# A change to a kernel

A Trainium2 kernel in Tile. Each change is traced through the code before it is run; then its result is given, and at the end why.

## The inputs

From the reference program:

~~~python
D_MODEL = 1024
BATCH = 1
SEQ = 2048
DEPTH = 1
DEC_BATCH = 8
DEC_SEQ = 4
PAST_LEN = 8192
PAGE_SIZE = 128
HEAD_DIM = 64
N_HEADS = 8
N_KV_HEADS = 2
GROUP = N_HEADS // N_KV_HEADS
ATTN_DIM = N_HEADS * HEAD_DIM
KV_DIM = N_KV_HEADS * HEAD_DIM
WINDOW = 128
BLOCK = WINDOW
ROPE_THETA = 500000.0
ROPE_DIM = HEAD_DIM // 4
CONV_DIM = D_MODEL // 2
CONV_WIDTH = 31
FFN_DIM = -(-8 * D_MODEL // (3 * 256)) * 256
RMS_EPS = 1e-6
LN_EPS = 1e-5
NEG_INF = -1e30
IN_SIZES = (ATTN_DIM, KV_DIM, KV_DIM, CONV_DIM, CONV_DIM, D_MODEL, D_MODEL)
IN_COLS = sum(IN_SIZES)
IN_SPLITS = tuple(int(s) for s in np.cumsum(IN_SIZES)[:-1])
kernel_name = "hybrid_conformer_conv_swa_sink_decoder_step"
_first_inputs = setup_inputs
_narrow_inputs = setup_inputs
~~~

The reference program's inputs, by name, type and shape:

~~~text
x_prompt: float32 [1, 2048, 1024]
x_sample: float32 [8, 4, 1024]
state_k_win: float32 [1, 8, 128, 2, 64]
state_v_win: float32 [1, 8, 128, 2, 64]
state_conv: float32 [1, 8, 30, 512]
c_prompt: float32 [1, 1024]
c_sample: float32 [8, 1024]
norm1_g: float32 [1, 1024]
norm2_g: float32 [1, 1024]
w_ada: float32 [1, 1024, 6144]
b_ada: float32 [1, 6144]
w_in: float32 [1, 1024, 3840]
sinks: float32 [1, 8]
w_attn_o: float32 [1, 512, 1024]
conv_w: float32 [1, 31, 512]
conv_b: float32 [1, 512]
conv_ln_g: float32 [1, 512]
conv_ln_b: float32 [1, 512]
w_conv_o: float32 [1, 512, 1024]
w_out: float32 [1, 1024, 1024]
w_ffn_in: float32 [1, 1024, 5632]
w_ffn_out: float32 [1, 2816, 1024]
final_norm_g: float32 [1024]
~~~

## The kernel

This version passes the check below. Parts that the changes do not touch are left out, as marked.

~~~python
from contextlib import ExitStack
import numpy as np
import concourse.bass as bass
import concourse.tile as tile
from concourse import mybir
from concourse._compat import with_exitstack
F32 = mybir.dt.float32
F32R = mybir.dt.float32r
AF = mybir.ActivationFunctionType
ALU = mybir.AluOpType
AX = mybir.AxisListType
D = 1024
T = 2048
NB_S = 8
S_LEN = 4
NS = NB_S * S_LEN
PAST = 8192
HD = 64
WIN = 128
CD = 512
CW = 31
FF = 2816
KD = D // 128
KC = CD // 128
KF = FF // 128
RMS_EPS = 1e-6
LN_EPS = 1e-5
NEG = -1e30
Q0, K0, V0, GA0, GB0, TA0, TC0 = 0, 512, 640, 768, 1280, 1792, 2816
GROUPS = [
# ... lines 31 to 33 left out
SLOT = 1056
VROWS = [("b_ada", 48), ("norm1_g", 8), ("norm2_g", 8), ("conv_b", 4), ("conv_ln_g", 4), ("conv_ln_b", 4)]
def host_constants():
    f = np.float32
    inv = (f(500000.0) ** (-np.arange(0, 16, 2, dtype=f) / f(16))).astype(f)
    pos = np.concatenate([np.arange(T, dtype=f), np.tile(PAST + np.arange(S_LEN, dtype=f), NB_S)]).astype(f)
# ... lines 40 to 66 left out
class Timed:
    def __init__(self, eng, cost):
        self.eng, self.cost, self.t = eng, cost, 0.0
    def __getattr__(self, name):
        f = getattr(self.eng, name)
        def call(*args, **kw):
            self.t += self.cost(name, args, kw)
            return f(*args, **kw)
        return call
def free_size(ap):
    n = 1
    for d in ap.shape[1:]:
        n *= d
    return n
def dve_cost(name, args, kw):
    n = free_size(kw["in_"] if name == "tensor_reduce" else kw["out"] if "out" in kw else args[0])
    if name == "memset":
        return n / 0.96 / 2
    if name == "reciprocal":
        n *= 8
    if name == "scalar_tensor_tensor":
        n += 65
    return (n + 60) / 0.96
def pe_cost(name, args, kw):
    if name == "transpose":
        return 109.0
    rhs = args[2]
    n = free_size(rhs)
    if rhs.dtype == F32:
        return 4 * max(n, 128) / 2.4
    return max(n, 256) / 2.4 + 2.6
class Builder:
    def __init__(self, ctx, tc, a, o):
        self.tc, self.nc, self.a, self.o = tc, tc.nc, a, o
        self.V = Timed(self.nc.vector, dve_cost)
        self.T = Timed(self.nc.tensor, pe_cost)
        P = bass.MemoryType.PSUM
        self.big = ctx.enter_context(tc.tile_pool(name="big", bufs=30))
        self.tmpp = ctx.enter_context(tc.tile_pool(name="tmpp", bufs=11))
        self.wrp = ctx.enter_context(tc.tile_pool(name="wrp", bufs=3))
        self.wpp = ctx.enter_context(tc.tile_pool(name="wpp", bufs=4))
        self.const = ctx.enter_context(tc.tile_pool(name="const", bufs=1))
        self.small = ctx.enter_context(tc.tile_pool(name="small", bufs=2))
        self.pmm = ctx.enter_context(tc.tile_pool(name="pmm", bufs=4, space=P))
        self.pss = ctx.enter_context(tc.tile_pool(name="pss", bufs=2, space=P))
        self.ptt = ctx.enter_context(tc.tile_pool(name="ptt", bufs=2, space=P))
        self.xT_d = [[self.dram(f"xT{g}_{f}", (128, GROUPS[g]["w"])) for f in range(KD)] for g in range(2)]
        self.gate_d = [[self.dram(f"gate{g}_{m}", (128, GROUPS[g]["w"])) for m in range(16)] for g in range(2)]
        self.tasks = []
# ... lines 116 to 118 left out
        self.bg = []
        self.plan = []
        self.raws, self.units = [], []
    def dram(self, name, shape):
        return self.nc.dram_tensor(name, shape, F32, kind="Internal").ap()
    def slot(self, name, w=SLOT, dt=F32):
        return self.big.tile([128, w], dt, tag="s", name=name)
    def tmp(self, name, w=512, dt=F32):
        return self.tmpp.tile([128, w], dt, tag="tmp", name=name)
    def mm(self):
        return self.pmm.tile([128, 512], F32, tag="mm", name="mm")
    def ps(self):
        return self.pss.tile([128, 512], F32, tag="ps", name="ps")
    def pt(self):
        return self.ptt.tile([128, 512], F32, tag="pt", name="pt")
    def add_unit(self, key, fill):
        self.plan.append((key, fill))
    def w_dma(self):
        i = len(self.raws)
        if i < self.n_boot:
            raw = self.slot("wr0", 1024)
        else:
            raw = self.wrp.tile([128, 1024], F32, tag="wr", name="wr")
        self.plan[i][1](raw)
        self.raws.append(raw)
    def w_conv(self):
        i = len(self.units)
        raw = self.raws[i]
        hi = self.wpp.tile([128, 1024], F32R, tag="wh", name="wh")
        lo = self.wpp.tile([128, 1024], F32R, tag="wl", name="wl")
        self.nc.scalar.activation(out=hi, in_=raw, func=AF.Copy)
        eng = self.V if i < self.n_boot else self.nc.gpsimd
        eng.tensor_tensor(out=lo, in0=raw, in1=hi.bitcast(F32), op=ALU.subtract)
        self.raws[i] = None
        self.units.append((hi, lo))
    NBUF = 4
    def w_prefetch(self):
        n = len(self.plan)
        while True:
            if len(self.raws) < min(n, max(self.n_raw, len(self.units) + 3)):
                self.w_dma()
            elif len(self.units) < min(n, self.done + self.NBUF) and len(self.units) < len(self.raws):
                self.w_conv()
            else:
                return
    def w_next(self, key):
        i = self.used
        assert self.plan[i][0] == key, (self.plan[i][0], key)
        self.used += 1
        self.w_prefetch()
        u = self.units[i]
        self.units[i] = None
        return u
    def w_done(self, n=1):
        self.done += n
        self.w_prefetch()
    def build_plan(self):
        nc, a = self.nc, self.a
        def cols(w, c0):
            def fill(raw):
                nc.sync.dma_start(out=raw.rearrange("p (k m) -> p k m", k=8),
                                  in_=w[:, c0:c0 + 128].rearrange("(k p) m -> p k m", p=128))
            return fill
        def qcols(j):
            def fill(raw):
                r = raw.rearrange("p (k m) -> p k m", k=8)
                for s, h in ((0, j), (1, 4 + j)):
                    nc.sync.dma_start(out=r[:, :, s * 64:s * 64 + 64],
                                      in_=a["w_in"][:, h * 64:h * 64 + 64].rearrange("(k p) m -> p k m", p=128))
            return fill
        def half(w, c0):
            def fill(raw):
                nc.sync.dma_start(out=raw.rearrange("p (k m) -> p k m", k=4),
                                  in_=w[:, c0:c0 + 256].rearrange("(k p) m -> p k m", p=128))
            return fill
        def ahalf(c0):
            def fill(raw):
                r = raw.rearrange("p (k m) -> p k m", k=4)
                for s in range(2):
                    nc.sync.dma_start(out=r[s * 64:s * 64 + 64],
                                      in_=a["w_attn_o"][s * 256:s * 256 + 256, c0:c0 + 256].rearrange("(j d) m -> d j m", d=64))
            return fill
        def rows(w, r0):
            def fill(raw):
                nc.sync.dma_start(out=raw, in_=w[r0:r0 + 128, :])
            return fill
        def ada(q, u):
            def fill(raw):
                nc.sync.dma_start(out=raw.rearrange("p (k m) -> p k m", k=2),
                                  in_=a["w_ada"][u * 256:u * 256 + 256, q * 512:q * 512 + 512].rearrange("(k p) m -> p k m", p=128))
            return fill
        w_in, ffi, ffo = a["w_in"], a["w_ffn_in"], a["w_ffn_out"]
        late = [(q, u) for q in range(4, 12) for u in range(4)]
        def add_in(key):
            fills = {"gb": lambda i: cols(w_in, GB0 + i * 128), "ga": lambda i: cols(w_in, GA0 + i * 128),
                     "k": lambda i: cols(w_in, K0), "v": lambda i: cols(w_in, V0), "q": qcols,
                     "gate": lambda i: cols(w_in, TA0 + i * 128)}
            self.add_unit(key, fills[key[0]](key[2]))
        order = self.in_order(0)
        for q in (2, 0):
            for u in range(4):
                self.add_unit(("ada", q, u), ada(q, u))
        for key in order[:2]:
            add_in(key)
        for q in (3, 1):
            for u in range(4):
                self.add_unit(("ada", q, u), ada(q, u))
        for key in order[2:4]:
            add_in(key)
        self.n_boot = len(self.plan)
        for g in range(2):
            for n, key in enumerate(self.in_order(g)):
                if g == 1 or n >= 4:
                    add_in(key)
                if g == 0 and n >= 4:
                    q, u = late.pop(0)
                    self.add_unit(("ada", q, u), ada(q, u))
            for m in range(4):
                self.add_unit(("ao", g, m), ahalf(m * 256))
                while late and g == 0 and (m < 3 or late):
                    q, u = late.pop(0)
                    self.add_unit(("ada", q, u), ada(q, u))
                    if m < 3 and len(late) % 2 == 0:
                        break
            for m in range(4):
                self.add_unit(("co", g, m), half(a["w_conv_o"], m * 256))
            for m in range(8):
                self.add_unit(("wo", g, m), cols(a["w_out"], m * 128))
            for key in self.ffn_order():
                if key[0] == "G1":
                    f = key[1]
                    self.add_unit(("fg", g, f), cols(ffi, f * 128))
                    self.add_unit(("fu", g, f), cols(ffi, FF + f * 128))
                else:
                    for f in (2 * key[1], 2 * key[1] + 1):
                        self.add_unit(("fo", g, f), rows(ffo, f * 128))
        self.used = self.done = self.n_raw = 0
    def in_order(self, g):
        out = []
        for i in (0, 1):
            out += [("gb", g, i), ("ga", g, i)]
        out += [("k", g, 0), ("v", g, 0)] + [("q", g, j) for j in range(4)]
        for i in (2, 3):
            out += [("gb", g, i), ("ga", g, i)]
        return out + [("gate", g, m) for m in range(16)]
    def ffn_order(self):
        out = [("G1", 0), ("G1", 1)]
        for p in range(1, KF // 2):
            out += [("G1", 2 * p), ("G2", p - 1), ("G1", 2 * p + 1)]
        return out + [("G2", KF // 2 - 1)]
    def step(self, gens, i=0):
        try:
            return next(gens[i])
        except StopIteration:
            gens.pop(i)
            return 1
    def pump(self, slack=2500):
        if self.tasks and self.T.t >= self.task_t:
            self.task_t = max(self.task_t, self.T.t - 3000) + self.task_dt
            self.step(self.tasks)
        self.V.t = max(self.V.t, self.T.t - 4000)
        i = 0
        while i < len(self.soon):
            if self.step(self.soon, i) is None:
                i += 1
        i = 0
        while i < len(self.bg) and self.V.t < self.T.t + slack:
            if self.step(self.bg, i) is None:
                i += 1
    def drain(self, tasks=True):
        while (tasks and self.tasks) or self.bg:
            if tasks and self.tasks:
                self.step(self.tasks)
            i = 0
            while i < len(self.bg):
                if self.step(self.bg, i) is None:
                    i += 1
        self.V.t = self.T.t
    def run(self, gen):
        for _ in gen:
            pass
    def gemm(self, ps, cw, terms, hi_first=False):
        n = len(terms)
        mms = []
        for wh, wl, xh, xl in terms:
            mms += [(0, wh, xh), (1, wh, xl), (0, wl, xh)]
        if hi_first:
            mms.sort(key=lambda t: t[0])
        for i, (_, w, x) in enumerate(mms):
            self.T.matmul(ps[:, :cw], w, x, start=(i == 0), stop=(i == 3 * n - 1))
    def gemm_tile(self, unit, act, c0, cw, nk=8, mo=0, hi_first=False):
        wh = unit[0].rearrange("p (k m) -> p k m", k=nk)
        wl = unit[1].rearrange("p (k m) -> p k m", k=nk)
        ps = self.mm()
        s = slice(mo * 128, mo * 128 + 128)
        self.gemm(ps, cw, [(wh[:, k, s], wl[:, k, s], act[k][0][:, c0:c0 + cw], act[k][1][:, c0:c0 + cw]) for k in range(nk)],
                  hi_first)
        return ps
    def gemm_group(self, keys, act, g, evac, hi_first=False, ready=None):
        units = [self.w_next(k) for k in keys]
        evs = [evac(k) for k in keys]
        chunks = GROUPS[g]["chunks"]
        for n, (c0, cw) in enumerate(chunks):
            while ready is not None and ready() < c0 + cw:
                self.step(self.bg)
            for u, ev in zip(units, evs):
                ps = self.gemm_tile(u, act, c0, cw, hi_first=hi_first)
                ev(ps, c0, cw)
                self.pump()
                if n == len(chunks) - 1:
                    self.w_done()
    def sample_cols(self, g, c0, cw):
        if g == 1 and c0 + cw == GROUPS[1]["w"]:
            return cw - NS, True
        return cw, False
    def bview(self, ap):
        return ap.rearrange("p (b t) -> p b t", t=S_LEN)
    def bvec(self, m, f):
        return m[:, f, 1:9].unsqueeze(2).to_broadcast([128, NB_S, S_LEN])
    def params(self):
        nc, a = self.nc, self.a
        c = self.const
        crow = self.slot("crow", 1024)
        nc.sync.dma_start(out=crow[0:1], in_=a["c_prompt"])
        nc.sync.dma_start(out=crow[1:9], in_=a["c_sample"])
        self.ident = c.tile([128, 128], F32, name="ident")
        nc.sync.dma_start(out=self.ident, in_=a["ident"])
        self.ones = c.tile([128, 128], F32, name="ones")
        self.V.memset(self.ones, 1.0)
        self.mean_d = c.tile([128, 1], F32, name="mean_d")
        self.V.memset(self.mean_d, 1.0 / D)
        self.mean_c = c.tile([128, 1], F32, name="mean_c")
        self.V.memset(self.mean_c, 1.0 / CD)
        self.mhalf = c.tile([128, 1], F32, name="mhalf")
        self.V.memset(self.mhalf, -0.5)
        ps = self.pt()
        for k in range(KD):
            self.T.transpose(ps[:, k * 9:k * 9 + 9], crow[:9, k * 128:k * 128 + 128], self.ident[:9, :9])
        cT = c.tile([128, KD, 9], F32, name="cT")
        nc.scalar.activation(out=cT.rearrange("p k b -> p (k b)"), in_=ps[:, :72], func=AF.Silu)
        self.cs2 = c.tile([128, KD, 18], F32R, name="cs2")
        self.V.tensor_copy(self.cs2[:, :, :9], cT)
        self.V.tensor_tensor(out=self.cs2[:, :, 9:], in0=cT, in1=self.cs2[:, :, :9].bitcast(F32), op=ALU.subtract)
        self.mods = {n: c.tile([128, KD, 9], F32, name=f"mod_{n}") for n in self.MODN}
    def params_vec(self):
        nc, a, c = self.nc, self.a, self.const
        rows = self.slot("vrows", 128)
        r0 = 0
        self.vec = c.tile([128, 76], F32, name="vec")
        self.voff = {}
        for name, n in VROWS:
            nc.sync.dma_start(out=rows[r0:r0 + n], in_=a[name].rearrange("o (n p) -> (o n) p", p=128))
            self.voff[name] = r0
            r0 += n
        ps = self.pt()
        self.T.transpose(ps[:, :r0], rows[:r0, :], self.ident[:r0, :r0])
        self.V.tensor_copy(self.vec, ps[:, :r0])
    def params2(self):
        nc, a, c = self.nc, self.a, self.const
        self.cw = c.tile([128, KC, CW], F32, name="cw")
        wr = self.slot("cwr", CD)
        nc.sync.dma_start(out=wr[:CW], in_=a["conv_w"][0])
        ps = self.pt()
        for i in range(KC):
            self.T.transpose(ps[:, i * CW:(i + 1) * CW], wr[:CW, i * 128:i * 128 + 128], self.ident[:CW, :CW])
        self.V.tensor_copy(self.cw.rearrange("p i w -> p (i w)"), ps[:, :KC * CW])
        self.sink = c.tile([128, 8], F32, name="sink")
        nc.sync.dma_start(out=self.sink, in_=a["sinks"][0].partition_broadcast(128))
        self.mask = c.tile([128, 256], F32, name="mask")
        nc.sync.dma_start(out=self.mask, in_=a["mask"][0])
        self.sink_s = c.tile([128, 2], F32, name="sink_s")
        for v in range(2):
            for j in range(4):
                nc.sync.dma_start(out=self.sink_s[j * 32:j * 32 + 32, v:v + 1],
                                  in_=a["sinks"][0, v * 4 + j:v * 4 + j + 1].partition_broadcast(32))
        self.kg = c.tile([128, 128 + SLOT], F32, name="kg")
        nc.gpsimd.memset(self.kg[:, :128], 0.0)
        self.uh = c.tile([128, KC, CW - 1], F32, name="uh")
        nc.gpsimd.memset(self.uh, 0.0)
        self.us = c.tile([128, KC, NS], F32, name="us")
        self.vz = []
        for i in range(3):
            t = c.tile([128, 2, 3, 64], F32R, name=f"vz{i}")
            nc.gpsimd.memset(t.bitcast(F32), 0.0)
            self.vz.append(t)
    def v(self, name, i):
        r = self.voff[name] + i
        return self.vec[:, r:r + 1]
    MODN = ("B1", "A1", "G1", "B2", "A2", "G2")
    def ada_unit(self, q, u):
        nc = self.nc
        w = self.w_next(("ada", q, u))
        wh, wl = (t.rearrange("p (k m) -> p k m", k=2) for t in w)
        if u == 0:
            self.ada_ps = self.mm()
        ps = self.ada_ps
        for k in range(2):
            c = self.cs2[:, 2 * u + k, :]
            self.T.matmul(ps[:18], c, wh[:, k], start=(u == 0 and k == 0), stop=False)
            self.T.matmul(ps[:18], c, wl[:, k], start=False, stop=(u == 3 and k == 1))
        self.w_done()
        if u == 0:
            self.ada_flush()
        if u < 3:
            return
        row = self.tmp("arow")
        self.V.tensor_copy(row[:18], ps[:18])
        def tail():
            pt = self.pt()
            for i in range(4):
                self.T.transpose(pt[:, i * 18:i * 18 + 18], row[:18, i * 128:i * 128 + 128], self.ident[:18, :18])
            n, f0 = self.MODN[q // 2], (q % 2) * 4
            dst = self.mods[n][:, f0:f0 + 4]
            p3 = pt[:, :72].rearrange("p (f b) -> p f b", f=4)
            r = self.voff["b_ada"] + q * 4
            self.V.tensor_tensor(out=dst, in0=p3[:, :, 9:], in1=self.vec[:, r:r + 4].unsqueeze(2).to_broadcast([128, 4, 9]), op=ALU.add)
            self.V.tensor_tensor(out=dst, in0=p3[:, :, :9], in1=dst, op=ALU.add)
            if n[0] == "A":
                r = self.voff["norm%s_g" % n[1]] + f0
                self.V.scalar_tensor_tensor(out=dst, in0=dst, scalar=1.0, in1=self.vec[:, r:r + 4].unsqueeze(2).to_broadcast([128, 4, 9]),
                                            op0=ALU.add, op1=ALU.mult)
        self.ada_tail = tail
    def ada_flush(self):
        if self.ada_tail is not None:
            self.ada_tail()
            self.ada_tail = None
    def ada_next(self):
        while self.used < len(self.plan) and self.plan[self.used][0][0] == "ada":
            self.ada_unit(*self.plan[self.used][0][1:])
    def tok_tiles(self, g, c0, cw):
        out = []
        c = c0
        while c < c0 + cw:
            w = min(128, c0 + cw - c)
            out.append((c, w))
            c += w
        return out
    def x_cols(self, g, c0, w):
        if c0 >= 1024:
            return self.a["x_sample"].rearrange("b t d -> (b t) d")[c0 - 1024:c0 - 1024 + w]
        t0 = GROUPS[g]["t0"] + c0
        return self.a["x_prompt"][0, t0:t0 + w]
    def x_load(self, g, c0, cw):
        out = []
        for c, w in self.tok_tiles(g, c0, cw):
            xt = self.slot("xt", 1024)
            self.nc.sync.dma_start(out=xt[:w], in_=self.x_cols(g, c, w))
            out.append((c, w, xt))
        return out
    def x_block(self, g, c0, cw, tiles, ss, keep):
        nc = self.nc
        for c, w, xt in tiles:
            for e in range(2):
                junk = self.tmp("junk")
                nc.scalar.activation(out=junk[:w], in_=xt[:w, e * 512:e * 512 + 512], func=AF.Square,
                                     accum_out=ss[:w, e, c // 128:c // 128 + 1])
        nf = min(KD, 512 // cw)
        for n, f0 in enumerate(range(0, KD, nf)):
            ps = self.pt()
            for f in range(f0, f0 + nf):
                for c, w, xt in tiles:
                    o = (f - f0) * cw + c - c0
                    self.T.transpose(ps[:, o:o + w], xt[:w, f * 128:f * 128 + 128], self.ident[:w, :w])
            dst = keep[f0] if keep is not None else self.tmp("xst")[:, :nf * cw]
            if n % 2:
                nc.scalar.activation(out=dst, in_=ps[:, :nf * cw], func=AF.Copy)
            else:
                self.V.tensor_copy(dst, ps[:, :nf * cw])
            for f in range(f0, f0 + nf):
                nc.sync.dma_start(out=self.xT_d[g][f][:, c0:c0 + cw], in_=dst[:, (f - f0) * cw:(f - f0 + 1) * cw])
            if n % 2:
                yield None
    def x_rstd(self, ss, t0, n):
        s = ss[:, 0, t0:t0 + n]
        self.V.tensor_tensor(out=s, in0=s, in1=ss[:, 1, t0:t0 + n], op=ALU.add)
        self.V.tensor_scalar(out=s, in0=s, scalar1=1.0 / D, scalar2=RMS_EPS, op0=ALU.mult, op1=ALU.add)
        self.nc.gpsimd.tensor_tensor(out=s, in0=s, in1=self.mhalf.to_broadcast([128, n]), op=ALU.pow)
    def x_second(self):
        ss = self.ss1
        blocks = [(i * 256, 256) for i in range(4)] + [(1024, NS)]
        tiles = self.x_load(1, *blocks[0])
        yield None
        for i, (c0, cw) in enumerate(blocks):
            nxt = self.x_load(1, *blocks[i + 1]) if i + 1 < len(blocks) else None
            yield from self.x_block(1, c0, cw, tiles, ss, None)
            tiles = nxt
        self.x_rstd(ss, 0, 9)
    def diag(self, r, t0, toks):
        dg = self.tmp("dg")
        full = sum(1 for _, w in toks if w == 128)
        if full:
            self.V.tensor_tensor(out=dg.rearrange("p (t q) -> p t q", q=128)[:, :full],
                                 in0=self.ident.unsqueeze(1).to_broadcast([128, full, 128]),
                                 in1=r[:, t0:t0 + full].unsqueeze(2).to_broadcast([128, full, 128]), op=ALU.mult)
        if full < len(toks):
            w = toks[-1][1]
            o = full * 128
            self.V.tensor_scalar(out=dg[:w, o:o + w], in0=self.ident[:w, :w], scalar1=r[:w, t0 + full:t0 + full + 1],
                                 scalar2=None, op0=ALU.mult)
        return dg
    def diag_bcast(self, dg, toks):
        ps = self.ps()
        full = sum(1 for _, w in toks if w == 128)
        if full:
            self.T.matmul(ps[:, :full * 128], self.ones, dg[:, :full * 128], start=True, stop=True)
        if full < len(toks):
            w = toks[-1][1]
            o = full * 128
            self.T.matmul(ps[:, o:o + w], self.ones[:w, :], dg[:w, o:o + w], start=True, stop=True)
        return ps
    def bcast_rows(self, r, t0, toks):
        return self.diag_bcast(self.diag(r, t0, toks), toks)
    def scaled(self, g, x, rb, A, f, c0, cw):
        pw, smp = self.sample_cols(g, c0, cw)
        t = self.tmp("t")
        self.V.scalar_tensor_tensor(out=t[:, :pw], in0=x[:, :pw], scalar=self.mods[A][:, f, 0:1], in1=rb[:, :pw],
                                    op0=ALU.mult, op1=ALU.mult)
        if smp:
            ts = self.bview(t[:, pw:cw])
            self.V.tensor_tensor(out=t[:, pw:cw], in0=x[:, pw:cw], in1=rb[:, pw:cw], op=ALU.mult)
            self.V.tensor_tensor(out=ts, in0=ts, in1=self.bvec(self.mods[A], f), op=ALU.mult)
            self.V.tensor_tensor(out=ts, in0=ts, in1=self.bvec(self.mods["B" + A[1]], f), op=ALU.add)
        return t
    def modulate(self, g, t, B, f, c0, cw, hi, lo):
        nc = self.nc
        pw, smp = self.sample_cols(g, c0, cw)
# ... lines 545 to 548 left out
        def low():
            self.V.scalar_tensor_tensor(out=lo[:, c0:c0 + pw], in0=t[:, :pw], scalar=bias, in1=hi[:, c0:c0 + pw].bitcast(F32),
                                        op0=ALU.add, op1=ALU.subtract)
            if smp:
                self.V.tensor_tensor(out=lo[:, c0 + pw:c0 + cw], in0=t[:, pw:cw], in1=hi[:, c0 + pw:c0 + cw].bitcast(F32),
                                     op=ALU.subtract)
# ... lines 555 to 557 left out
    def flush_low(self):
        if self.low is not None:
            self.low()
            self.low = None
    def h_chunk(self, g, keep, rb, c0, cw, fs=range(KD)):
        for f in fs:
            if self.h[f] is None:
                self.h[f] = (self.slot("hh", dt=F32R), self.slot("hl", dt=F32R))
            xv = keep[f] if keep is not None else self.x_fetch()
            t = self.scaled(g, xv, rb, "A1", f, c0, cw)
            self.modulate(g, t, "B1", f, c0, cw, *self.h[f])
            yield 0
        self.flush_low()
    def x_fetch(self, n=1):
        while self.x_order and len(self.xs) < 3 + n:
            f, c0, cw = self.x_order.pop(0)
            t = self.tmp("xx")
            self.nc.sync.dma_start(out=t[:, :cw], in_=self.xT_d[1][f][:, c0:c0 + cw])
            self.xs.append(t[:, :cw])
        return self.xs.pop(0) if n else None
    def h_second(self):
        rbs = []
        for c0, cw in GROUPS[1]["chunks"]:
# ... lines 581 to 596 left out
        for i, (c0, cw) in enumerate(GROUPS[1]["chunks"]):
# ... lines 598 to 600 left out
    def in_evac(self, key):
        nc = self.nc
        kind, g, i = key
        W = GROUPS[g]["w"]
        if kind == "gb":
            sg = self.sg = self.slot("sg")
            def evac(ps, c0, cw):
                nc.scalar.activation(out=sg[:, c0:c0 + cw], in_=ps[:, :cw], func=AF.Sigmoid)
# ... lines 609 to 612 left out
            def evac(ps, c0, cw):
                pw, smp = self.sample_cols(g, c0, cw)
                self.V.tensor_tensor(out=u[:, CW - 1 + c0:CW - 1 + c0 + pw], in0=ps[:, :pw], in1=sg[:, c0:c0 + pw], op=ALU.mult)
                if smp:
                    self.V.tensor_tensor(out=self.us[:, i], in0=ps[:, pw:cw], in1=sg[:, c0 + pw:c0 + cw], op=ALU.mult)
        elif kind in "kvq":
# ... lines 619 to 634 left out
            def evac(ps, c0, cw):
                nc.scalar.activation(out=dst[:, c0:c0 + cw], in_=ps[:, :cw], func=AF.Copy)
        else:
            def evac(ps, c0, cw):
                st = self.tmp("gst")
                nc.scalar.activation(out=st[:, :cw], in_=ps[:, :cw], func=AF.Copy)
                nc.sync.dma_start(out=self.gate_d[g][i][:, c0:c0 + cw], in_=st[:, :cw])
        return evac
    def in_done(self, key):
        nc = self.nc
        kind, g, i = key
        W = GROUPS[g]["w"]
# ... lines 647 to 659 left out
    def mixer_in(self, g, skip=0):
        order = self.in_order(g)[skip:]
        if g == 1:
            self.boot_state(g)
            self.tasks += self.finals
            self.task_dt = 4000
            self.gemm_group(order[:3], self.h, g, self.in_evac, True, lambda: self.h_ready)
            for key in order[:3]:
                self.in_done(key)
            order = order[3:]
        for key in order:
            if key[0] == "k":
                while self.tasks:
                    self.step(self.tasks)
                self.task_dt = 4700
            self.gemm_group([key], self.h, g, self.in_evac)
            self.in_done(key)
            if key == ("gate", g, 14):
                self.gate_start(g)
            if g == 0:
                self.ada_next()
        self.h = None
    def boot_state(self, g):
        self.q = []
        self.u = [None] * KC
        self.u_ready = [False] * KC
# ... lines 686 to 692 left out
        def rest():
            yield None
            self.V.tensor_tensor(out=x[:80], in0=x[:80], in1=cos[:80, :W], op=ALU.mult)
            yield None
            self.V.tensor_tensor(out=x[:80], in0=x[:80], in1=sw[:80, :W], op=ALU.add)
            if then is not None:
                yield None
                then()
        self.soon.append(rest())
    def hist_raws(self):
        raws = [self.tmp("hraw") for _ in range(2)]
        for r in range(2):
            self.nc.sync.dma_start(out=raws[r][:120], in_=self.a["state_conv"][0, r * 4:r * 4 + 4].rearrange("b t c -> (b t) c"))
        return raws
    def hist_load(self, raws):
        hist = [self.slot(f"hist{i}", 2 * NB_S * 34).rearrange("p (i b t) -> p i b t", i=2, b=NB_S) for i in range(2)]
        def fill():
            for r in range(2):
                ps = self.pt()
                for i in range(KC):
                    self.T.transpose(ps[:, i * 120:i * 120 + 120], raws[r][:120, i * 128:i * 128 + 128], self.ident[:120, :120])
                for i in range(KC):
                    self.V.tensor_copy(hist[i // 2][:, i % 2, r * 4:r * 4 + 4, :CW - 1],
                                       ps[:, i * 120:i * 120 + 120].rearrange("p (b t) -> p b t", t=CW - 1))
                raws[r] = None
                yield None
            for i in range(KC):
                self.V.tensor_copy(hist[i // 2][:, i % 2, :, CW - 1:], self.bview(self.us[:, i]))
        return hist, fill()
    def conv_state_out(self):
        nc, o = self.nc, self.o
        ps = self.pt()
        for i in range(KC):
            self.T.transpose(ps[:NS, i * 128:i * 128 + 128], self.us[:, i], self.ident)
        st = self.tmp("cst")
        nc.scalar.activation(out=st[:NS], in_=ps[:NS], func=AF.Copy)
        for b in range(NB_S):
            nc.sync.dma_start(out=o["conv_sample"][0, b, CW - 1 - S_LEN:], in_=st[b * S_LEN:(b + 1) * S_LEN])
        nc.sync.dma_start(out=o["conv_sample"][0, :, :CW - 1 - S_LEN], in_=self.a["state_conv"][0, :, S_LEN:])
# ... lines 732 to 778 left out
        self.V.tensor_tensor(out=sm[:, :W], in0=dw[0][:, :W], in1=dw[1][:, :W], op=ALU.add)
# ... lines 780 to 784 left out
        for c0, cw in chunks:
# ... lines 786 to 799 left out
        for c0, cw in chunks:
# ... lines 801 to 814 left out
    def rstd_bcast(self, g, sm, c0, cw, ones, eps):
# ... lines 816 to 819 left out
        vs = self.small.tile([128, 4], F32, tag="vs", name="vs")
# ... lines 821 to 834 left out
    def vz_write(self, z, src, w=128):
        nc = self.nc
        src = src.rearrange("p (v d) -> p v d", v=2)
        nc.scalar.activation(out=z[:w, 0, 0:3:2], in_=src, func=AF.Copy)
        self.V.tensor_tensor(out=z[:w, 1, 0:3:2], in0=src, in1=z[:w, 0, 0:3:2].bitcast(F32), op=ALU.subtract)
    def vz_read(self, z, hl, kv, w=128):
        return z[:w, hl, kv:kv + 2].rearrange("p a d -> p (a d)")
    def v_block(self, g, n, i):
        nc = self.nc
        ps = self.pt()
        self.T.transpose(ps[:, :128], self.vT[:, n * 128:n * 128 + 128], self.ident)
        self.vz_write(self.vz[i], ps[:, :128])
        if g == 1 and n == 7:
            st = self.tmp("vst", 128)
            self.V.tensor_copy(st, ps[:, :128])
            nc.sync.dma_start(out=self.o["v_win_prompt"][0, 0].rearrange("t v d -> t (v d)"), in_=st)
    def attn_scores(self, n, kv, mask):
        nc = self.nc
        r = slice(kv * 64, kv * 64 + 64)
        mx = self.small.tile([128, 4], F32, tag="mx", name="mx")
        es = self.small.tile([128, 4], F32, tag="es", name="es")
        den = self.small.tile([128, 4], F32, tag="den", name="den")
        P = []
# ... lines 858 to 869 left out
        self.V.scalar_tensor_tensor(out=mx, in0=mx, scalar=0.125, in1=sink, op0=ALU.mult, op1=ALU.max)
        self.V.tensor_tensor(out=es, in0=sink, in1=mx, op=ALU.subtract)
        self.V.tensor_scalar(out=mx, in0=mx, scalar1=-1.0, scalar2=None, op0=ALU.mult)
# ... lines 873 to 876 left out
    def attn_normalise(self, st):
        nc = self.nc
        P, den, es = st
        self.V.tensor_tensor(out=den, in0=den, in1=es, op=ALU.add)
        self.V.reciprocal(out=den, in_=den)
        for j in range(4):
            nc.gpsimd.tensor_scalar(out=P[j], in0=P[j], scalar1=den[:, j:j + 1], scalar2=0.0, op0=ALU.mult, op1=ALU.add)
    def attn_transpose(self, st):
        nc = self.nc
        out = []
        for s in range(2):
            ps = self.pt()
            for j in range(4):
                self.T.transpose(ps[:, j * 128:j * 128 + 128], st[0][j][:, s * 128:s * 128 + 128], self.ident)
            hi, lo = self.tmp("pth", dt=F32R), self.tmp("ptl", dt=F32R)
            nc.scalar.activation(out=hi, in_=ps, func=AF.Copy)
            self.V.tensor_tensor(out=lo, in0=ps, in1=hi.bitcast(F32), op=ALU.subtract)
            out.append((hi, lo))
        return out
    def attn_pv(self, o, bi, kv, pt):
        nc = self.nc
        for s, (hi, lo) in enumerate(pt):
            z = self.vz[(bi + s) % 3]
            zh, zl = self.vz_read(z, 0, kv), self.vz_read(z, 1, kv)
            self.T.matmul(o, zh, hi, start=(kv == 0 and s == 0), stop=False)
            self.T.matmul(o, zh, lo, start=False, stop=False)
            self.T.matmul(o, zl, hi, start=False, stop=(kv == 1 and s == 1))
    def attn_gen(self, g):
# ... lines 905 to 913 left out
        def pv_first():
            prev["p1"] = self.attn_transpose(prev.pop("s1"))
            prev["o"] = self.mm()
            self.attn_pv(prev["o"], prev["bi"], 0, prev.pop("p0"))
        def pv_second():
            n, o = prev["n"], prev["o"]
            self.attn_pv(o, prev["bi"], 1, prev.pop("p1"))
            for j in range(4):
                nc.scalar.activation(out=self.q[j][:, n * 128:n * 128 + 128], in_=o[:, j * 128:j * 128 + 128], func=AF.Copy)
# ... lines 923 to 953 left out
        W = GROUPS[g]["w"]
# ... lines 955 to 959 left out
    def sample_attn(self):
# ... lines 961 to 978 left out
        for c0, cw in ((0, 512), (512, 512), (1024, NS)):
            masks.append(self.tmp("smask"))
            nc.sync.dma_start(out=masks[-1][:, :cw], in_=a["smask"][:, c0:c0 + cw])
        for name, src in (("k", self.kg[:, 1152:1184]), ("v", self.vT[:, 1024:1056])):
            ps = self.pt()
            self.T.transpose(ps[:NS, :128], src, self.ident)
            st = self.small.tile([NS, 128], F32, tag=name + "new", name=name + "new", bufs=1)
# ... lines 986 to 993 left out
        for kv in range(2):
            r = slice(kv * 64, kv * 64 + 64)
            sc = self.slot("sc")
            mx = self.small.tile([128, 8], F32, tag="smx", name="smx", bufs=1)
# ... lines 998 to 1048 left out
        yield 0
    def split(self, src, W, name, eng=None):
        nc = self.nc
        hi, lo = self.slot(name + "h", dt=F32R), self.slot(name + "l", dt=F32R)
        nc.scalar.activation(out=hi[:, :W], in_=src[:, :W], func=AF.Copy)
        (eng or nc.vector).tensor_tensor(out=lo[:, :W], in0=src[:, :W], in1=hi[:, :W].bitcast(F32), op=ALU.subtract)
        return hi, lo
    def gate_start(self, g):
        self.gate_order = [(m, c0, cw) for m in range(16) for c0, cw in GROUPS[g]["chunks"]]
        self.gates = []
        self.gate_fill(g, 4)
    def gate_fill(self, g, n):
        while self.gate_order and len(self.gates) < n:
            m, c0, cw = self.gate_order.pop(0)
            t = self.tmp("gl")
            self.nc.sync.dma_start(out=t[:, :cw], in_=self.gate_d[g][m][:, c0:c0 + cw])
            self.gates.append([t[:, :cw], False])
    def gate_next(self, g):
        self.gate_fill(g, 5)
        for e in self.gates[:2]:
            if not e[1]:
                self.nc.scalar.activation(out=e[0], in_=e[0], func=AF.Sigmoid)
                e[1] = True
        return self.gates.pop(0)[0]
# ... lines 1073 to 1118 left out
        def xload(m):
            t = self.slot("x2")
            nc.sync.dma_start(out=t[:, :W], in_=self.xT_d[g][m])
            xl.append(t)
# ... lines 1123 to 1130 left out
            def evac(ps, c0, cw):
                self.residual(g, ps, x2, "G1", m, c0, cw)
                s = slice(c0, c0 + cw)
                if m == 0:
                    nc.scalar.activation(out=self.sq[:, s], in_=x2[:, s], func=AF.Square)
                else:
                    q = self.tmp("sqt")
                    nc.scalar.activation(out=q[:, :cw], in_=x2[:, s], func=AF.Square)
                    self.V.tensor_tensor(out=self.sq[:, s], in0=self.sq[:, s], in1=q[:, :cw], op=ALU.add)
                if m == 7 and c0 == 0:
                    self.bg.append(self.norm2(g))
# ... lines 1142 to 1150 left out
    def residual(self, g, ps, x2, Gn, m, c0, cw):
        nc = self.nc
        pw, smp = self.sample_cols(g, c0, cw)
        xs = x2[:, c0:c0 + pw]
        self.V.scalar_tensor_tensor(out=xs, in0=ps[:, :pw], scalar=self.mods[Gn][:, m, 0:1], in1=xs, op0=ALU.mult, op1=ALU.add)
        if smp:
            t = self.small.tile([128, NS], F32, tag="rs", name="rs")
            self.V.tensor_tensor(out=self.bview(t), in0=self.bview(ps[:, pw:cw]), in1=self.bvec(self.mods[Gn], m), op=ALU.mult)
            self.V.tensor_tensor(out=x2[:, c0 + pw:c0 + cw], in0=x2[:, c0 + pw:c0 + cw], in1=t, op=ALU.add)
    def norm2(self, g):
        chunks = GROUPS[g]["chunks"]
        yield None
        for c0, cw in chunks:
# ... lines 1164 to 1184 left out
        self.sq = None
    def ffn_group(self, fs, g, h, act, hi_first=False):
        nc = self.nc
        sgs = {}
# ... lines 1189 to 1192 left out
                def ev(ps, c0, cw):
                    sg = sgs[f][c0] = self.tmp("fsg")
                    nc.scalar.activation(out=sg[:, :cw], in_=ps[:, :cw], func=AF.Silu)
# ... lines 1196 to 1198 left out
                def ev(ps, c0, cw):
                    sg = sgs[f].pop(c0)[:, :cw]
                    self.V.tensor_tensor(out=sg, in0=ps[:, :cw], in1=sg, op=ALU.mult)
                    nc.scalar.activation(out=hi[:, c0:c0 + cw], in_=sg, func=AF.Copy)
                    nc.gpsimd.tensor_tensor(out=lo[:, c0:c0 + cw], in0=sg, in1=hi[:, c0:c0 + cw].bitcast(F32), op=ALU.subtract)
# ... lines 1204 to 1209 left out
    def ffn(self, g, tail):
# ... lines 1211 to 1217 left out
        for step, key in enumerate(order):
# ... lines 1219 to 1225 left out
            else:
# ... lines 1227 to 1235 left out
                for c0, cw in chunks:
# ... lines 1237 to 1243 left out
                    if last:
                        (self.tasks if g == 1 else self.finals).append(self.final(g, c0, cw, self.x2))
                self.w_done(2)
                for f in fs:
                    del act[f]
    def final(self, g, c0, cw, x2):
        nc = self.nc
        for c, w in self.tok_tiles(g, c0, cw):
            pa, pb = self.ps(), self.pt()
            ss = self.small.tile([128, 2], F32, tag="fs", name="fs")
            ys = []
            for i, ps in enumerate((pa, pb)):
                y = self.tmp("y")
                ys.append(y)
                for f in range(4):
                    self.T.transpose(ps[:w, f * 128:f * 128 + 128], x2[i * 4 + f][:, c:c + w], self.ident)
                nc.scalar.activation(out=y[:w], in_=ps[:w], func=AF.Square, accum_out=ss[:w, i:i + 1])
            self.V.tensor_tensor(out=ss[:w, 0:1], in0=ss[:w, 0:1], in1=ss[:w, 1:2], op=ALU.add)
            self.V.tensor_scalar(out=ss[:w, 0:1], in0=ss[:w, 0:1], scalar1=1.0 / D, scalar2=RMS_EPS, op0=ALU.mult, op1=ALU.add)
            nc.gpsimd.tensor_tensor(out=ss[:w, 0:1], in0=ss[:w, 0:1], in1=self.mhalf[:w], op=ALU.pow)
            ysam = self.o["y_sample"].rearrange("b t d -> (b t) d")
            for i, (ps, y) in enumerate(zip((pa, pb), ys)):
                s = slice(i * 512, i * 512 + 512)
                self.V.scalar_tensor_tensor(out=y[:w], in0=ps[:w], scalar=ss[:w, 0:1], in1=self.gf[:w, s], op0=ALU.mult, op1=ALU.mult)
                t0 = GROUPS[g]["t0"] + c
                k = min(w, 1024 - c)
                if k > 0:
                    nc.sync.dma_start(out=self.o["y_prompt"][0, t0:t0 + k, s], in_=y[:k])
                if k < w:
                    k = max(k, 0)
                    nc.sync.dma_start(out=ysam[c + k - 1024:c + w - 1024, s], in_=y[k:w])
            yield 0
    def boot(self):
        nc = self.nc
        (c0, cw), (c1, _) = GROUPS[0]["chunks"]
        x0 = self.x_load(0, c0, cw)
        self.n_raw = 16
        self.w_prefetch()
        def halves():
            pair = [self.slot(f"xT{f}", 1024) for f in range(KD // 2)]
            return [p[:, e:e + 512] for p in pair for e in (0, 512)]
        keep = halves()
        ss0 = self.const.tile([128, 2, 9], F32, name="ss0")
        self.ss1 = self.const.tile([128, 2, 9], F32, name="ss1")
        self.V.memset(self.ss1, 1.0)
        self.run(self.x_block(0, c0, cw, x0, ss0, keep))
        x0 = None
        self.x_rstd(ss0, 0, 4)
        toks = self.tok_tiles(0, c0, cw)
        dg = self.diag(ss0[:, 0], 0, toks)
        self.h = [None] * KD
        order = self.in_order(0)[:4]
        self.boot_state(0)
        for u in range(4):
            self.ada_unit(2, u)
        rb = self.diag_bcast(dg, toks)
        for u in range(4):
            self.ada_unit(0, u)
        self.n_raw = self.n_boot
        wu = [self.w_next(k) for k in order[:2]]
        pss = []
        def part(i, k0):
            if k0 == 0:
                pss.append(self.mm())
            ps = pss[i]
            wh, wl = (t.rearrange("p (k m) -> p k m", k=8) for t in wu[i])
            for k in range(k0, k0 + 4):
                xh, xl = (t[:, c0:c0 + cw] for t in self.h[k])
                self.T.matmul(ps[:, :cw], wh[:, k], xh, start=(k == 0), stop=False)
                self.T.matmul(ps[:, :cw], wh[:, k], xl, start=False, stop=False)
                self.T.matmul(ps[:, :cw], wl[:, k], xh, start=False, stop=(k == 7))
        self.ada_unit(3, 0)
        self.run(self.h_chunk(0, keep, rb, c0, cw, range(4)))
        for u in range(1, 4):
            self.ada_unit(3, u)
        part(0, 0)
        self.ada_unit(1, 0)
        self.ada_unit(1, 1)
        part(1, 0)
        self.ada_unit(1, 2)
        self.ada_unit(1, 3)
        x1 = self.x_load(0, c1, cw)
        self.ada_flush()
        self.run(self.h_chunk(0, keep, rb, c0, cw, range(4, 8)))
        rb = None
        keep = halves()
        self.params2()
        evs = [self.in_evac(k) for k in order]
        for i in range(2):
            part(i, 4)
            evs[i](pss[i], c0, cw)
        wu += [self.w_next(k) for k in order[2:]]
        evs[2](self.gemm_tile(wu[2], self.h, c0, cw), c0, cw)
        self.run(self.x_block(0, c1, cw, x1, ss0, keep))
        self.x_rstd(ss0, 4, 4)
        toks = self.tok_tiles(0, c1, cw)
        dg = self.diag(ss0[:, 0], 4, toks)
        evs[3](self.gemm_tile(wu[3], self.h, c0, cw), c0, cw)
        rb = self.diag_bcast(dg, toks)
        self.run(self.h_chunk(0, keep, rb, c1, cw))
        rb = keep = None
        for i, key in enumerate(order):
            ps = self.gemm_tile(wu[i], self.h, c1, cw, hi_first=(i == 0))
            evs[i](ps, c1, cw)
            self.w_done()
            self.in_done(key)
            self.pump()
        self.bg.insert(0, self.x_second())
    def program(self):
        nc = self.nc
        self.build_plan()
        self.low = self.ada_tail = self.h2 = None
        self.h2_ready = 0
        self.m_free = False
        self.finals = []
        self.params()
        self.params_vec()
        self.boot()
        for g in range(2):
            self.mixer_in(g, 4 if g == 0 else 0)
            self.mixer_out(g)
            self.h2_ready = 0
            self.ffn(g, None)
            self.m_free = False
            if g == 0:
                n = len(self.bg)
                while self.h_ready == 0:
                    self.step(self.bg)
        self.drain()
@with_exitstack
def trunk_kernel(ctx: ExitStack, tc: tile.TileContext, a, o):
    b = Builder(ctx, tc, a, o)
    with tc.manual_schedule():
        b.program()
_INS = ["x_prompt", "x_sample", "state_k_win", "state_v_win", "state_conv", "c_prompt", "c_sample", "norm1_g", "norm2_g",
        "w_ada", "b_ada", "w_in", "sinks", "w_attn_o", "conv_w", "conv_b", "conv_ln_g", "conv_ln_b", "w_conv_o", "w_out",
        "w_ffn_in", "w_ffn_out", "final_norm_g"]
_SQUEEZE = {"w_ada", "w_in", "w_attn_o", "w_conv_o", "w_out", "w_ffn_in", "w_ffn_out"}
_OUTS = [
# ... lines 1383 to 1386 left out
def kernel(**inputs):
    import concourse.bacc as bacc
    from concourse.bass_utils import run_bass_kernel_spmd
    nc = bacc.Bacc("TRN2", target_bir_lowering=False, num_devices=1)
    arrays, a, o = {}, {}, {}
    for name in _INS:
# ... lines 1393 to 1396 left out
        a[name] = nc.dram_tensor(f"in_{name}", x.shape, mybir.dt.from_np(x.dtype), kind="ExternalInput").ap()
    for name, x in host_constants().items():
        arrays[f"const_{name}"] = x
        a[name] = nc.dram_tensor(f"const_{name}", x.shape, F32, kind="ExternalInput").ap()
    for name, shape in _OUTS:
        o[name] = nc.dram_tensor(f"out_{name}", shape, F32, kind="ExternalOutput").ap()
# ... lines 1403 to 1407 left out
~~~

## The check

Each version is built for the chip and then run in the instruction-level simulator with its race detector on. The run must end, and the outputs must be finite and agree with the reference within bounds. A version can fail by a data race, a semaphore race, a deadlock, NaN or inf, wrong values, a read of memory that it has not written, or a refusal by the build. The simulator fills memory that was never written with NaN and refuses most reads of bytes that still belong to an earlier tile. Tile gives a tile its slot at its first write; tiles of one tag take their slots in the order in which the code first writes them, while other ready work may be reordered; a deadlock over slots is found when the kernel is built.

## Change 1, to the kernel above

~~~diff
--- before.py
+++ after.py
@@ -144,20 +144,25 @@
     def w_conv(self):
         i = len(self.units)
         raw = self.raws[i]
-        hi = self.wpp.tile([128, 1024], F32R, tag="wh", name="wh")
-        lo = self.wpp.tile([128, 1024], F32R, tag="wl", name="wl")
+        if i in self.boot_ada:
+            hi, lo = self.slot("bh", 1024, F32R), self.slot("bl", 1024, F32R)
+        else:
+            hi = self.wpp.tile([128, 1024], F32R, tag="wh", name="wh")
+            lo = self.wpp.tile([128, 1024], F32R, tag="wl", name="wl")
         self.nc.scalar.activation(out=hi, in_=raw, func=AF.Copy)
-        eng = self.V if i < self.n_boot else self.nc.gpsimd
+        eng = self.V if i < self.n_boot and i % 3 else self.nc.gpsimd
         eng.tensor_tensor(out=lo, in0=raw, in1=hi.bitcast(F32), op=ALU.subtract)
         self.raws[i] = None
         self.units.append((hi, lo))
     NBUF = 4
-    def w_prefetch(self):
+    def w_prefetch(self, conv=True):
         n = len(self.plan)
         while True:
-            if len(self.raws) < min(n, max(self.n_raw, len(self.units) + 3)):
+            nu = len(self.units)
+            ahead = 8 if nu < self.n_boot - 8 else 6 if nu < self.n_boot else 3
+            if len(self.raws) < min(n, max(min(nu + ahead, self.n_boot), nu + 3)):
                 self.w_dma()
-            elif len(self.units) < min(n, self.done + self.NBUF) and len(self.units) < len(self.raws):
+            elif conv and nu < min(n, self.done + (5 if nu < self.n_boot - 2 else self.NBUF)) and nu < len(self.raws):
                 self.w_conv()
             else:
                 return
@@ -226,6 +231,7 @@
         for key in order[2:4]:
             add_in(key)
         self.n_boot = len(self.plan)
+        self.boot_ada = {i for i, (key, _) in enumerate(self.plan) if key[0] == "ada"}
         for g in range(2):
             for n, key in enumerate(self.in_order(g)):
                 if g == 1 or n >= 4:
@@ -252,7 +258,7 @@
                 else:
                     for f in (2 * key[1], 2 * key[1] + 1):
                         self.add_unit(("fo", g, f), rows(ffo, f * 128))
-        self.used = self.done = self.n_raw = 0
+        self.used = self.done = 0
     def in_order(self, g):
         out = []
         for i in (0, 1):
@@ -335,14 +341,16 @@
         return ap.rearrange("p (b t) -> p b t", t=S_LEN)
     def bvec(self, m, f):
         return m[:, f, 1:9].unsqueeze(2).to_broadcast([128, NB_S, S_LEN])
-    def params(self):
+    def params_load(self):
         nc, a = self.nc, self.a
-        c = self.const
-        crow = self.slot("crow", 1024)
+        crow = self.crow = self.slot("crow", 1024)
         nc.sync.dma_start(out=crow[0:1], in_=a["c_prompt"])
         nc.sync.dma_start(out=crow[1:9], in_=a["c_sample"])
-        self.ident = c.tile([128, 128], F32, name="ident")
+        self.ident = self.const.tile([128, 128], F32, name="ident")
         nc.sync.dma_start(out=self.ident, in_=a["ident"])
+    def params(self):
+        nc, c, crow = self.nc, self.const, self.crow
+        self.crow = None
         self.ones = c.tile([128, 128], F32, name="ones")
         self.V.memset(self.ones, 1.0)
         self.mean_d = c.tile([128, 1], F32, name="mean_d")
@@ -467,11 +475,6 @@
         return out
     def x_block(self, g, c0, cw, tiles, ss, keep):
         nc = self.nc
-        for c, w, xt in tiles:
-            for e in range(2):
-                junk = self.tmp("junk")
-                nc.scalar.activation(out=junk[:w], in_=xt[:w, e * 512:e * 512 + 512], func=AF.Square,
-                                     accum_out=ss[:w, e, c // 128:c // 128 + 1])
         nf = min(KD, 512 // cw)
         for n, f0 in enumerate(range(0, KD, nf)):
             ps = self.pt()
@@ -484,10 +487,19 @@
                 nc.scalar.activation(out=dst, in_=ps[:, :nf * cw], func=AF.Copy)
             else:
                 self.V.tensor_copy(dst, ps[:, :nf * cw])
-            for f in range(f0, f0 + nf):
-                nc.sync.dma_start(out=self.xT_d[g][f][:, c0:c0 + cw], in_=dst[:, (f - f0) * cw:(f - f0 + 1) * cw])
-            if n % 2:
-                yield None
+            if keep is None:
+                for f in range(f0, f0 + nf):
+                    nc.sync.dma_start(out=self.xT_d[g][f][:, c0:c0 + cw], in_=dst[:, (f - f0) * cw:(f - f0 + 1) * cw])
+                if n % 2:
+                    yield None
+        for c, w, xt in tiles:
+            for e in range(2):
+                junk = self.tmp("junk")
+                nc.scalar.activation(out=junk[:w], in_=xt[:w, e * 512:e * 512 + 512], func=AF.Square,
+                                     accum_out=ss[:w, e, c // 128:c // 128 + 1])
+    def x_spill(self, g, c0, cw, keep):
+        for f in range(KD):
+            self.nc.sync.dma_start(out=self.xT_d[g][f][:, c0:c0 + cw], in_=keep[f])
     def x_rstd(self, ss, t0, n):
         s = ss[:, 0, t0:t0 + n]
         self.V.tensor_tensor(out=s, in0=s, in1=ss[:, 1, t0:t0 + n], op=ALU.add)
@@ -1276,9 +1288,11 @@
     def boot(self):
         nc = self.nc
         (c0, cw), (c1, _) = GROUPS[0]["chunks"]
+        self.params_load()
         x0 = self.x_load(0, c0, cw)
-        self.n_raw = 16
-        self.w_prefetch()
+        self.params()
+        self.params_vec()
+        self.w_prefetch(conv=False)
         def halves():
             pair = [self.slot(f"xT{f}", 1024) for f in range(KD // 2)]
             return [p[:, e:e + 512] for p in pair for e in (0, 512)]
@@ -1299,7 +1313,6 @@
         rb = self.diag_bcast(dg, toks)
         for u in range(4):
             self.ada_unit(0, u)
-        self.n_raw = self.n_boot
         wu = [self.w_next(k) for k in order[:2]]
         pss = []
         def part(i, k0):
@@ -1325,6 +1338,7 @@
         x1 = self.x_load(0, c1, cw)
         self.ada_flush()
         self.run(self.h_chunk(0, keep, rb, c0, cw, range(4, 8)))
+        self.x_spill(0, c0, cw, keep)
         rb = None
         keep = halves()
         self.params2()
@@ -1341,6 +1355,7 @@
         evs[3](self.gemm_tile(wu[3], self.h, c0, cw), c0, cw)
         rb = self.diag_bcast(dg, toks)
         self.run(self.h_chunk(0, keep, rb, c1, cw))
+        self.x_spill(0, c1, cw, keep)
         rb = keep = None
         for i, key in enumerate(order):
             ps = self.gemm_tile(wu[i], self.h, c1, cw, hi_first=(i == 0))
@@ -1356,8 +1371,6 @@
         self.h2_ready = 0
         self.m_free = False
         self.finals = []
-        self.params()
-        self.params_vec()
         self.boot()
         for g in range(2):
             self.mixer_in(g, 4 if g == 0 else 0)
~~~

### Trace

1. The diff, in order.
 - w_conv: boot ada units take `hi`/`lo` from pool big (tag "s", 30 slots) instead of wpp. The subtract goes to gpsimd when `i % 3 == 0`.
 - w_prefetch: a `conv` flag; look-ahead of 8, 6 or 3 raws; unit limit done+5 before n_boot-2.
 - build_plan: `boot_ada` set; `n_raw` removed.
 - params is split into params_load (crow, ident) and params.
 - x_block: squares move after the transposes; the xT_d store stays only for `keep is None`.
 - x_spill: new, stores `keep` to xT_d.
 - boot: calls params_load, x_load, params, params_vec, w_prefetch(conv=False), two x_spill. program loses two calls.

2. Constants. Two groups of ada (q 2, 0), two order keys, two groups of ada (q 3, 1), two keys: 8+2+8+2 gives n_boot = 20. Units 0-7 and 10-17 are ada; 8, 9, 18, 19 are gb/ga. `boot_ada` is set right after n_boot, before the later ada units, so it holds exactly 16 indices. build_plan runs before boot, so the set exists before w_conv reads it.

3. Does the split leave a name or byte unwritten? params_load writes crow[0:1], crow[1:9] and ident. params binds `nc, c, crow`, and its remaining printed lines use no `a`. It writes ones, mhalf, cs2 and mods; params_vec writes vec. All precede x_block, x_rstd (reads mhalf) and diag_bcast (reads ones). ada_tail is set to None in program before boot. The printed readers of `n_raw` are all replaced; an unseen reader cannot be judged.

4. Does pool big run out of slots? First trips: crow 1, x0 4, vrows 1. crow and vrows are last read in params and params_vec. w_prefetch(conv=False): nu = 0, bound min(8, 20) = 8, so 8 raws, then the `conv` test is false and the loop returns. halves adds 4: at most 4+8+4 = 16, plus crow and vrows 18. After x_block x0 has no later reader: 12.

5. ada_unit(2,0): w_next calls w_prefetch with done = 0, limit 5. Each conversion takes 2 slots and frees a raw, then one raw is added. At nu = 5: 10 converted + 8 raws + 4 keep = 22. w_done inside ada_unit converts unit 5 after the matmuls of unit 0 are issued; even if unit 0's pair still counts, 24. Steady trips stay at 24 or below.

6. Middle trip: done = 8 gives limit 13, raws 19. Live pairs 10, 11, 12 are 6, raws 13-18 are 6, keep 4: 16. Then unit 10 is used and h_chunk(0..3) adds 8: about 24. ada_unit(3,1): done = 10, nu = 15: pairs 12-14 are 6, local pair 2, raws 15-19 are 5, keep 4, h 8 = 25, with one transient raw 26. This is under 30.

7. Last trips: at ada_unit(1,0) done = 13, nu = 17 < 18, limit 18, unit 17 converts. At nu = 18 the limit falls to done+4. done = 15 converts unit 18, done = 16 unit 19. All boot raws are then gone. x1 4, keep 4, h 8 = 16, then h 16 gives 24. x_spill reads the old keep right after this h_chunk. The new keep is first written in the second x_block. At that point h 16, x1 4, new keep 4, plus sg/u of four keys give 28; cwr is read for the last time inside params2. Even counting cwr it is 29. Every slot needed has an earlier finished user in code order, so no wait points forward.

8. Does wpp (4 buffers each of wh, wl) overflow? Before the final loop only 8, 9, 18, 19 are there: exactly four. Unit 20 converts at done = 17, in the w_done that follows the last matmul of wu[0] (unit 8) in the loop. Its slot's last reader is earlier in code order. wrp (3): at nu = 18 the bound is max(20, 21) = 21, one wrp raw; nu = 19 gives 22; nu = 20 gives 23, so three. Raw 23 needs nu = 21, after unit 20's conversion frees one. That closes.

9. Does the prefetch loop end? Raws grow to a bound fixed by nu, nu to a bound fixed by done; both stop. For nu >= 20 the bound is nu+3 and the limit done+4, with the old behaviour. Each used unit must exist: w_next(9) with done = 8 has nu = 13, w_next(18) and w_next(19) with done = 16 have nu = 20.

10. Are the new operands legal? `slot("bh", 1024, F32R)` matches slot(name, w, dt); rearranged k=2 it is [128,2,512], as ada_unit reads. gpsimd tensor_tensor reads raw and hi and writes lo, all in SBUF; the Trainium skill's PSUM page bars GpSimd only from PSUM. The producers still write F32R directly, as the matmuls take it.

11. x_block ordering. With keep, keep[f] is 512 wide and nf = 1, so f0 = f. Squares write ss columns 0-3, then x_rstd reads them, afterwards in code. For x_second the squares come after the last yield but before `tiles = nxt`, and the final x_rstd follows all five blocks. The sample block has cw = 32, nf = 8, one PSUM tile of 256 columns, column 8, rows 32 and up from the memset of ss1. Both paths write before reading.

12. x_spill: does it store what was stored before? scaled writes only its tmp t, so keep is unmodified by h_chunk. The 8 stores of [128,512] cover c0:c0+cw; both chunks cover group 0's columns. The reader `self.xT_d[g][m]` sits in mixer_out, after boot in code, and the DRAM dependency goes through the same tracked tensors. The keep slots cannot be overwritten before the stores read them, since Tile waits on all accessors.

13. tmp (11): junk is short-lived, dg lives across the four q=2 units beside one arow. PSUM mm: two pss plus ada_ps, with the order untouched.

14. Indirect effect: units 0, 3, 6, 9, 12, 15, 18 no longer add to V.t, about 7 x 1129 ns. pump compares V.t with T.t, so some background steps may move earlier. conv_gen and attn_gen lie in lines left out, so their slot use under the shift cannot be added up; Tile still orders accesses.

15. Weighing: no printed line yields a fault. The riskiest new access is the bh/bl pairs sharing big with raws, keep and h; the peak of 26 there and 28-29 later against 30 closes it. The remainder is the shifted pump interleaving. The forecast is a pass.

Verdict before the run: it passes the check (chance of passing: 82 in 100).

### Result

The version passed the check.

## Why change 1 passed

A near version deadlocked:

~~~text
DeadlockException: Deadlock detected!
Tile wr_446 (needed by I-447, InstDMACopy from kernel.py::212) is waiting for a slot of tag 'wr' (without tag= or offset=, a tile's tag is its name) of pool 'wrp' (bufs=3); all of that tag's slots are held by wr_400, wr_410, wr_420.
If the tiles on a line above must be live at the same time, raise bufs= for their tag or give some of them another tag.
  line 1416, in kernel: with tile.TileContext(nc) as tc:
~~~

From that version to this one:

~~~diff
--- before.py
+++ after.py
@@ -161,5 +161,5 @@
             nu = len(self.units)
             ahead = 8 if nu < self.n_boot - 8 else 6 if nu < self.n_boot else 3
-            if len(self.raws) < min(n, nu + ahead):
+            if len(self.raws) < min(n, max(min(nu + ahead, self.n_boot), nu + 3)):
                 self.w_dma()
             elif conv and nu < min(n, self.done + (5 if nu < self.n_boot - 2 else self.NBUF)) and nu < len(self.raws):
~~~

The change could most easily have broken in the raw look-ahead at the end of the boot units. Raws 0-19 go to pool big (`if i < self.n_boot`); from raw 20 on they take tag "wr", which has `bufs=3`. The new `ahead` is 8, then 6. This version caps the long look-ahead: `max(min(nu + ahead, self.n_boot), nu + 3)`. So nu = 18 permits 21 raws, 19 permits 22 and 20 permits 23: raws 20, 21 and 22, exactly three. Raw 23 waits for nu = 21, when w_conv has read raw 20.

The near version used `nu + ahead` uncapped. At nu = 18 it permits 24 raws, so the fourth "wr" tile is loaded before unit 20 is converted, and that conversion comes later in the code, at done = 17. Its message fits: wr_446 waits while wr_400, wr_410 and wr_420 hold all three slots. That these are raws 23 and 20-22 is likely from the count; the message does not give unit numbers. The message supplies half of the rule: a tile needs a free slot of its tag, and here three tiles hold all three. That raw 20 is released only by later code is read from the printed code, not from the message.

On a chip. No chip run of this version is shown, and a pass in the simulator leaves that open.

The trace in hindsight. Step 8 decided it: its bounds of 21, 22 and 23, and raw 23 only at nu = 21, recount correctly and are the margin that the near version lost. Step 15 nevertheless ranks pool big as the riskiest place and does not mention "wr". Step 3 is false in one point: params only creates the `mods` tiles, and the tail in ada_unit writes them (`dst = self.mods[n][:, f0:f0 + 4]`) after the first x_block; those writes still come before h_chunk reads them, so the verdict does not rest on it. Step 7's 28 counts slots for u, whose allocation in in_evac is left out, so that part is an assumption; the pass shows that pool big did not deadlock, but not its peak. Step 14 leaves the pump shift open because conv_gen and attn_gen are left out; the pass settles that for the simulator.

To carry over. When a change lengthens a prefetch whose tiles switch to a smaller pool at some index, count the outstanding tiles of the smaller tag at that switch and compare them with its bufs before the first conversion that frees one.
